# Reordering the value-projection, norm and forget-gate prologue, with the gate transposes and scan moved into the attention phase

A Trainium2 kernel in Tile, reviewed for correctness before it was run.

## The reference

~~~python
import jax, jax.numpy as jnp
from jax import lax
import numpy as np
D_MODEL = 1024
BATCH = 1
SEQ = 1024
DEPTH = 1
CHUNK = 64
N_MEM = 256
HEAD_DIM = 64
D_MIX = D_MODEL
FOX_HEADS = D_MIX // 2 // HEAD_DIM
CHK_HEADS = D_MIX // 2 // HEAD_DIM
D_FOX = FOX_HEADS * HEAD_DIM
D_CHK = CHK_HEADS * HEAD_DIM
LEFT_CHUNKS = 8
BAND = (LEFT_CHUNKS + 1) * CHUNK
MAX_REL = 128
N_REL = 2 * MAX_REL + 1
Q_BLOCK = 128
MEM_HEADS = 4
MEM_HEAD_DIM = D_MODEL // MEM_HEADS
D_FF = 4 * D_MODEL
EPS = 1e-6
D_IN = 3 * D_FOX + FOX_HEADS + 3 * D_CHK
kernel_name = 'hybrid_fox_chunkrel_memxattn_block'
def rmsnorm(x, g):
    xf = x.astype(jnp.float32)
    y = xf * lax.rsqrt(jnp.mean(xf * xf, axis=-1, keepdims=True) + EPS) * g.astype(jnp.float32)
    return y.astype(x.dtype)
def forgetting_attention(q, k, v, f_logit):
    S = q.shape[1]
    Dh = q.shape[-1]
    scale = Dh ** -0.5
    logf = jax.nn.log_sigmoid(f_logit.astype(jnp.float32))
    c = jnp.cumsum(logf, axis=1).transpose(0, 2, 1)
    pos = jnp.arange(S)
    outs = []
    for i in range(S // Q_BLOCK):
        q0, q1 = i * Q_BLOCK, (i + 1) * Q_BLOCK
        qb = q[:, q0:q1]
        kb = k[:, :q1]
        vb = v[:, :q1]
        logits = jnp.einsum('bqhd,bkhd->bhqk', qb, kb).astype(jnp.float32) * scale
        logits = logits + c[:, :, q0:q1, None] - c[:, :, None, :q1]
        causal = pos[q0:q1, None] >= pos[None, :q1]
        logits = jnp.where(causal[None, None], logits, -jnp.inf)
        p = jax.nn.softmax(logits, axis=-1).astype(v.dtype)
        outs.append(jnp.einsum('bhqk,bkhd->bqhd', p, vb))
    return jnp.concatenate(outs, axis=1)
def _rel_index():
    i = np.arange(CHUNK)[:, None]
    m = np.arange(BAND)[None, :]
    rel = i + LEFT_CHUNKS * CHUNK - m
    return np.clip(rel, -MAX_REL, MAX_REL) + MAX_REL
def chunked_relpos_attention(q, k, v, rel_table):
    B, S, H, Dh = q.shape
    NC = S // CHUNK
    scale = Dh ** -0.5
    qc = q.reshape(B, NC, CHUNK, H, Dh)
    pad = ((0, 0), (LEFT_CHUNKS * CHUNK, 0), (0, 0), (0, 0))
    kp = jnp.pad(k, pad).reshape(B, NC + LEFT_CHUNKS, CHUNK, H, Dh)
    vp = jnp.pad(v, pad).reshape(B, NC + LEFT_CHUNKS, CHUNK, H, Dh)
    kband = jnp.concatenate([kp[:, j:j + NC] for j in range(LEFT_CHUNKS + 1)], axis=2)
    vband = jnp.concatenate([vp[:, j:j + NC] for j in range(LEFT_CHUNKS + 1)], axis=2)
    bias = rel_table.astype(jnp.float32)[:, _rel_index()]
    key_pos = jnp.arange(NC)[:, None] * CHUNK + jnp.arange(BAND)[None, :] - LEFT_CHUNKS * CHUNK
    valid = key_pos >= 0
    logits = jnp.einsum('bcqhd,bckhd->bhcqk', qc, kband).astype(jnp.float32) * scale
    logits = logits + bias[None, :, None]
    logits = jnp.where(valid[None, None, :, None, :], logits, -jnp.inf)
    p = jax.nn.softmax(logits, axis=-1).astype(v.dtype)
    out = jnp.einsum('bhcqk,bckhd->bcqhd', p, vband)
    return out.reshape(B, S, H, Dh)
def memory_cross_attention(h, mem_n, w_mq, w_mk, w_mv, w_mo):
    B, S, _ = h.shape
    M = mem_n.shape[1]
    q = (h @ w_mq).reshape(B, S, MEM_HEADS, MEM_HEAD_DIM)
    k = (mem_n @ w_mk).reshape(B, M, MEM_HEADS, MEM_HEAD_DIM)
    v = (mem_n @ w_mv).reshape(B, M, MEM_HEADS, MEM_HEAD_DIM)
    logits = jnp.einsum('bshd,bmhd->bhsm', q, k).astype(jnp.float32) * (MEM_HEAD_DIM ** -0.5)
    p = jax.nn.softmax(logits, axis=-1).astype(v.dtype)
    o = jnp.einsum('bhsm,bmhd->bshd', p, v).reshape(B, S, D_MODEL)
    return o @ w_mo
def setup_inputs(seed: int = 0) -> dict:
    key = jax.random.key(seed)
    ks = jax.random.split(key, 24)
    f32 = jnp.float32
    def w(k, shape, fan_in):
        return jax.random.normal(k, shape, f32) * fan_in ** -0.5
    def gain(k, n):
        return 1.0 + 0.05 * jax.random.normal(k, (DEPTH, n), f32)
    return {
        'x': jax.random.normal(ks[0], (BATCH, SEQ, D_MODEL), f32),
        'mem': jax.random.normal(ks[1], (BATCH, N_MEM, D_MODEL), f32),
        'w_in': w(ks[2], (DEPTH, D_MODEL, D_IN), D_MODEL),
        'b_fgt': 3.0 + 0.1 * jax.random.normal(ks[3], (DEPTH, FOX_HEADS), f32),
        'rel_bias': 0.2 * jax.random.normal(ks[4], (DEPTH, CHK_HEADS, N_REL), f32),
        'g_fox_out': gain(ks[5], D_FOX),
        'g_chk_out': gain(ks[6], D_CHK),
        'w_out': w(ks[7], (DEPTH, D_MIX, D_MODEL), D_MIX),
        'g_mix_pre': gain(ks[8], D_MODEL),
        'g_mix_post': gain(ks[9], D_MODEL),
        'g_mem_kv': gain(ks[10], D_MODEL),
        'w_mq': w(ks[11], (DEPTH, D_MODEL, D_MODEL), D_MODEL),
        'w_mk': w(ks[12], (DEPTH, D_MODEL, D_MODEL), D_MODEL),
        'w_mv': w(ks[13], (DEPTH, D_MODEL, D_MODEL), D_MODEL),
        'w_mo': w(ks[14], (DEPTH, D_MODEL, D_MODEL), D_MODEL),
        'g_mem_pre': gain(ks[15], D_MODEL),
        'g_mem_post': gain(ks[16], D_MODEL),
        'w_ff1': w(ks[17], (DEPTH, D_MODEL, D_FF), D_MODEL),
        'w_ff2': w(ks[18], (DEPTH, D_FF, D_MODEL), D_FF),
        'g_ff_pre': gain(ks[19], D_MODEL),
        'g_ff_post': gain(ks[20], D_MODEL),
    }
def reference(x, mem, w_in, b_fgt, rel_bias, g_fox_out, g_chk_out, w_out, g_mix_pre, g_mix_post,
              g_mem_kv, w_mq, w_mk, w_mv, w_mo, g_mem_pre, g_mem_post,
              w_ff1, w_ff2, g_ff_pre, g_ff_post):
    B, S, _ = x.shape
    for l in range(DEPTH):
        h = rmsnorm(x, g_mix_pre[l])
        proj = h @ w_in[l]
        o0 = 0
        fq = proj[..., o0:o0 + D_FOX]; o0 += D_FOX
        fk = proj[..., o0:o0 + D_FOX]; o0 += D_FOX
        fv = proj[..., o0:o0 + D_FOX]; o0 += D_FOX
        f_logit = proj[..., o0:o0 + FOX_HEADS] + b_fgt[l]; o0 += FOX_HEADS
        cq = proj[..., o0:o0 + D_CHK]; o0 += D_CHK
        ck = proj[..., o0:o0 + D_CHK]; o0 += D_CHK
        cv = proj[..., o0:o0 + D_CHK]
        shp_f = (B, S, FOX_HEADS, HEAD_DIM)
        shp_c = (B, S, CHK_HEADS, HEAD_DIM)
        y_fox = forgetting_attention(fq.reshape(shp_f), fk.reshape(shp_f), fv.reshape(shp_f), f_logit)
        y_chk = chunked_relpos_attention(cq.reshape(shp_c), ck.reshape(shp_c), cv.reshape(shp_c), rel_bias[l])
        y = jnp.concatenate([rmsnorm(y_fox.reshape(B, S, D_FOX), g_fox_out[l]),
                             rmsnorm(y_chk.reshape(B, S, D_CHK), g_chk_out[l])], axis=-1)
        x = x + rmsnorm(y @ w_out[l], g_mix_post[l])
        h = rmsnorm(x, g_mem_pre[l])
        mem_n = rmsnorm(mem, g_mem_kv[l])
        y = memory_cross_attention(h, mem_n, w_mq[l], w_mk[l], w_mv[l], w_mo[l])
        x = x + rmsnorm(y, g_mem_post[l])
        h = rmsnorm(x, g_ff_pre[l])
        y = jnp.square(jax.nn.relu(h @ w_ff1[l])) @ w_ff2[l]
        x = x + rmsnorm(y, g_ff_post[l])
    return x
_drawn_inputs = setup_inputs
def setup_inputs(seed=0):
    import zlib
    import numpy as np
    out = dict(_drawn_inputs(seed))
    spreads = {}
    factors = {}
    for name, (base, spread) in spreads.items():
        noise = np.random.default_rng([zlib.crc32(name.encode()), seed]).standard_normal(out[name].shape)
        drawn = base * np.exp(spread * noise) if base else spread * noise
        out[name] = __import__('jax').numpy.asarray(drawn.astype(out[name].dtype))
    for name, factor in factors.items():
        out[name] = (out[name] * factor).astype(out[name].dtype)
    return out
~~~

## The kernel before

This version passed the check below.

Parts that the change does not touch are left out, as marked.

~~~python
import math
from contextlib import ExitStack
import concourse.bass as bass
import concourse.tile as tile
from concourse import mybir
from concourse.masks import make_identity
F32 = mybir.dt.float32
F32R = mybir.dt.float32r
BF16 = mybir.dt.bfloat16
AF = mybir.ActivationFunctionType
ALU = mybir.AluOpType
PSUM = bass.MemoryType.PSUM
DRAM = bass.MemoryType.DRAM
P = 128
S = 1024
D = 1024
KC = D // P
TB = S // P
HT = 512
NM = 256
FF = 4096
EPS = 1e-6
BIG = 1e30
# ... lines 24 to 35 left out
class Flow:
# ... lines 37 to 41 left out
    def past(self, at):
        return at + 0.2 <= self.now
    def put(self, eng, at, cost, call, then=None, level=0):
        self.count += 1
        self.waiting[eng].append((level, at, self.count, cost, call, then))
    def load(self, at, call, then=None, took=4.5):
        self.put("D", at, 0.55, call, then and (lambda end: then(end + took)))
    def chain(self, at, parts, then=None, level=2):
        if not parts:
            return then and then(at)
# ... lines 52 to 99 left out
def build(ctx, tc, nc, out, t):
    def pool(name, bufs=1, space=None, stack=ctx, **kw):
        if space is not None:
            kw["space"] = space
        return stack.enter_context(tc.tile_pool(name=name, bufs=bufs, reuse_waits="tile", **kw))
# ... lines 105 to 110 left out
    def mm_tile(shape, name, tag="mm"):
        return psp.tile(shape, F32, tag=tag, bufs=2, name=name)
    def u4(name, shape, dt=F32R):
        return up.tile(list(shape), dt, tag="u4", bufs=34, name=name)
# ... lines 115 to 128 left out
    def rstd_of(ss, name):
        r = small.tile([P, 1], F32, tag="rstd", bufs=8, name=name)
# ... lines 131 to 136 left out
    ident = const.tile([P, P], F32, name="ident")
    make_identity(nc, ident)
    mhalf = const.tile([P, 4], F32, name="mhalf")
    nc.vector.memset(mhalf, -0.5)
    o512 = const.tile([P, 1], F32, name="o512")
    nc.vector.memset(o512, 1.0 / 512.0)
    ones = const.tile([P, P], F32, name="ones")
    nc.vector.memset(ones, 1.0)
    bfgt = const.tile([P, 8], F32, name="bfgt")
    gcol = const.tile([P, KC], F32, name="gcol")
    gp = const.tile([P, KC], F32, name="gp")
    rall = const.tile([P, TB], F32, name="rall")
    od = [[[dr.tile([P, HT], F32, name=f"od{k}_{h}{m}") for m in "hl"] for h in range(2)] for k in range(KC)]
    yd = [dr.tile([P, D], F32, name=f"yd{b}") for b in range(TB)]
    x1d = [dr.tile([P, D], F32, name=f"x1d{b}") for b in range(TB)]
    x2d = [dr.tile([P, D], F32, name=f"x2d{b}") for b in range(TB)]
    rd = dr.tile([8, 768], F32, name="rd")
    md = [dr.tile([P, D], F32, name=f"md{b}") for b in range(2)]
    cd = dr.tile([8, S], F32, name="cd")
    p1s = ExitStack()
    p1 = pool("p1", stack=p1s)
    def gain(p, src, name, tag="gbc"):
        g = p.tile([P, D], F32, tag=tag, bufs=2, name=name)
# ... lines 160 to 162 left out
    def bias_rows(part):
        if part == 0:
            rows.extend(p1.tile([8, 768], F32, tag="sp", bufs=5, name=k) for k in ("rrow", "rsrc"))
# ... lines 166 to 171 left out
    fcol = p1.tile([P, TB, 8], F32, tag="fcol", name="fcol")
    ORDER = tuple((kind, pr) for kind in "fc" for pr in range(4))
    HALVES = [(slice(a * 64, a * 64 + 64), slice(64 - a * 64, 128 - a * 64)) for a in range(2)]
# ... lines 175 to 179 left out
    def there(*keys):
        return all(flow.past(seen.get(k, math.inf)) for k in keys)
    def mark(key):
        return lambda at: seen.__setitem__(key, at)
    def raw_tile(name):
        return wp.tile([P, D], F32, tag="wraw", bufs=3, name=name)
# ... lines 186 to 188 left out
    class Stock:
        def __init__(self):
# ... lines 191 to 212 left out
            self.home = {("q", 0): "u4", ("k", 0): "u4", ("wo", 0, 1, 0): "u4", ("wo", 0, 1, 1): "u4", ("wo", 1, 1, 0): "wq", ("wo", 1, 1, 1): "u4"}
            self.home.update({("mk", nb): "u4" for nb in range(1, KC, 2)})
            self.home.update({("mv", nh, kp): "u4" for nh in range(2) for kp in (1, 3)})
            turn = 0
            for b in self.blocks:
                if b[0][0] in ("mq", "mo"):
                    if b[0][:3] == ("mo", 1, 1):
                        self.home[b[0]] = "u4"
                    elif b[0][:2] != ("mo", 1):
                        self.home[b[0]] = ("w", "w", "wq")[turn % 3]
                        turn += 1
            self.raw, self.w, self.turned = {}, {}, 0
            self.to_load, self.to_split = list(self.blocks), []
        def load(self, n=1):
            for _ in range(n):
                key, src, shape = self.to_load.pop(0)
                raw = wp.tile(shape, F32, tag="wraw", bufs=3, name="wraw" + "_".join(map(str, key)))
                nc.sync.dma_start(raw, src)
                self.raw[key] = raw
                self.to_split.append(key)
        def hi(self, key):
            raw, nm = self.raw[key], "_".join(map(str, key))
            home, shape = self.home.get(key, "w"), list(raw.shape)
            if home == "w":
                w = [wp.tile(shape, F32R, tag=x, bufs=2, name=x + nm) for x in ("whi", "wlo")]
            elif home == "wq":
                w = [p2x.tile(shape, F32R, tag="wq", bufs=2, name=x + nm) for x in ("whi", "wlo")]
# ... lines 240 to 250 left out
        def split_now(self, n):
            for _ in range(n):
                key = self.to_split.pop(0)
                self.hi(key)
                for half in range(2):
                    self.lo(key, nc.gpsimd, half)
                seen[key] = 0.0
            seen.update({("raw", key): 0.0 for key in self.to_split})
        def done(self, key):
            home = self.home.get(key, "w")
            for _ in range(1 + (home == "u4")):
                free[home].give(flow.end)
        def pump(self):
            while self.to_load:
                if isinstance(self.to_load[0], str):
                    n = 3 if self.to_load[0] == "norm" else 2
                    if not free["raw"].ready(n):
                        break
                    for _ in range(n):
                        free["raw"].take()
                    (mem_norm if self.to_load.pop(0) == "norm" else mem_loads)()
                    break
                if not free["raw"].ready():
# ... lines 274 to 276 left out
                self.load()
                flow.put("D", flow.now, 0.55, lambda: None, lambda at, k=key: seen.__setitem__(("raw", k), at + 4.2))
            while self.to_split and there(("raw", self.to_split[0])):
                key = self.to_split[0]
# ... lines 281 to 287 left out
                vec = key[0] not in "qkv" and (key[0] != "mk" or key[1] % 2)
                self.turned += 1
                def halves(at, key=key, eng="V" if vec else "G"):
                    e = nc.vector if eng == "V" else nc.gpsimd
                    last = lambda end: (seen.__setitem__(key, end), free["raw"].give(end))
                    if eng == "V":
                        flow.put(eng, at, 1.22, lambda: self.lo(key, e), last, 1)
                    else:
                        flow.put(eng, at, 1.3, lambda: self.lo(key, e, 0), lambda end: flow.put(
                            eng, end, 1.3, lambda: self.lo(key, e, 1), last, 2), 2)
                flow.put("S", flow.now, 1.06, lambda key=key: self.hi(key), halves, 2)
    def forget_gates():
        z, e, l, u = [p1.tile([P, TB, 8], F32, tag="fg", bufs=4, name=f"f{n}") for n in "zelu"]
        ea, la, ua = [p1.tile([8, S], F32, tag="klo", bufs=4, name=f"f{n}a") for n in "elu"]
        vec, act = nc.vector, nc.scalar
        calls = [lambda b=b: vec.tensor_add(z[:, b, :], fcol[:, b, :], bfgt) for b in range(TB)]
        rows_ = lambda: [calls.pop(0)() for _ in range(TB)]
        parts = [
            rows_,
            lambda: vec.tensor_scalar(l, z, -1.0, None, op0=ALU.mult),
            lambda: vec.tensor_tensor(l, l, z, op=ALU.min),
            lambda: act.activation(e, l, AF.Exp),
            lambda: vec.tensor_scalar(u, e, 1.0, None, op0=ALU.add),
            lambda: act.activation(l, u, AF.Ln),
            lambda: vec.scalar_tensor_tensor(e, u, 1.0, e, op0=ALU.subtract, op1=ALU.subtract),
            lambda: act.activation(u, l, AF.Exp, scale=-1.0),
            lambda: vec.tensor_tensor(e, e, u, op=ALU.mult),
            lambda: vec.tensor_sub(e, e, l),
            lambda: vec.scalar_tensor_tensor(e, z, 0.0, e, op0=ALU.min, op1=ALU.add)]
        def turn(g):
            tr = mm_tile([8, 4, P], f"ftr{g}", "s")
            for j in range(4):
                nc.tensor.transpose(tr[:, j, :], e[:, g * 4 + j, :], ident)
            act.activation(ea[:, g * HT:(g + 1) * HT], tr.rearrange("p a b -> p (a b)"), AF.Copy)
        def scan():
            vec.memset(ua, 0.0)
            vec.tensor_tensor_scan(la, ea, ua, 0.0, op0=ALU.add, op1=ALU.add)
        return parts, turn, scan, lambda: nc.sync.dma_start(cd, la)
    bias, qs, kd, kl, vs2, probs, trs, pvs = {}, {}, {}, {}, {}, {}, {}, {}
    heads = [(n, a) for n in range(8) for a in range(2)]
    groups = lambda n: (3, 2, 1, 0) if ORDER[n][0] == "f" else range(4)
    units = [(n, a, g) for n, a in heads for g in groups(n)]
    class Biases:
        def __init__(self):
            self.left = list(heads)
        def pump(self):
            while self.left and free["bias"].ready():
                n, a = self.left[0]
                kind, pr = ORDER[n]
                if kind == "f" and not there("gates"):
                    break
                self.left.pop(0)
                free["bias"].take()
                h = pr * 2 + a
                def load(n=n, a=a, kind=kind, h=h):
                    bt = bias[n, a] = p1.tile([P, S], F32, tag="bias", bufs=2, name=f"bias{kind}{h}")
                    if kind == "f":
                        nc.sync.dma_start(bt, cd[h:h + 1, :].to_broadcast([P, S]))
                    else:
                        row = rd[h:h + 1, :]
# ... lines 348 to 352 left out
                if kind == "f":
                    flow.load(flow.now, load, lambda at, n=n, a=a: (mark(("bias", n, a))(at), mask_block(n, a, TB - 1, at)))
                else:
                    flow.load(flow.now, load, lambda at, n=n, a=a: flow.put(
                        "G", at, 0.3, lambda: edges(bias[n, a]), mark(("bias", n, a))))
    def block_range(kind, i):
        return 0 if kind == "f" else max(0, i - 4)
# ... lines 360 to 365 left out
    def score_steps():
# ... lines 367 to 370 left out
        for n, a in heads:
            kind, pr = ORDER[n]
            h = pr * 2 + a
            for g in groups(n):
                probs[n, a, g] = {}
                for q in (1, 0) if kind == "f" else (0, 1):
# ... lines 377 to 383 left out
                    mn = small.tile([P, 2], F32, tag="mn", bufs=6, name=f"mn{nm}")
                    fresh = g > 1 or not probs[n, a, g]
                    for j, (o, w) in enumerate(pieces):
# ... lines 387 to 392 left out
                        if fresh and not j:
                            free["sp"].take()
                            tile_ = p1.tile([P, S], F32, tag="sp", bufs=5, name=f"sp{nm}")
                        sp = tile_ if g > 1 else tile_[:, q * HT:(q + 1) * HT]
                        ps = mm_tile([P, HT], f"s{nm}{j}", "s")
                        qb = qs[n, a][:, i * P:(i + 1) * P]
                        nc.tensor.matmul(ps[:, :wide], qb, kd[n, a][:, k0 + o:k0 + o + wide], start=True, stop=False)
# ... lines 400 to 407 left out
                        else:
                            sm = small.tile([P, 2], F32, tag="sm", bufs=6, name=f"sm{nm}")
# ... lines 410 to 416 left out
                            def after(at, rest=rest, key=("p", n, a, g, q), end_of_head=end_of_head, kind=kind, i=i):
# ... lines 418 to 420 left out
                                if end_of_head:
                                    free["bias"].give(at)
                                flow.chain(at, rest, mark(key), 0)
                            go = lambda at, w=w, reduce=reduce, after=after: flow.put("V", at, 0.36 + w / 1250, reduce, after)
                            if kind == "f":
# ... lines 426 to 430 left out
            for what, m in (("u4", 2), ("klo", 1)):
                for _ in range(m):
                    free[what].give(flow.end)
        seen["scored"] = flow.end
    def key_steps(n, g):
        kind = ORDER[n][0]
# ... lines 437 to 446 left out
    def turn_steps():
        for n, a, g in units:
            for c, (kbs, slots, dead) in enumerate(key_steps(n, g)):
# ... lines 450 to 457 left out
                ph = p1.tile([P, 4, P], F32R, tag="ph", bufs=2, name=f"ph{nm}")
                pl = p1.tile([P, 4, P], F32R, tag="pl", bufs=2, name=f"pl{nm}")
# ... lines 460 to 475 left out
    def value_steps():
        landed = [all_of(("od", k), 32) for k in range(2)]
        for n, a, g in units:
# ... lines 479 to 482 left out
            for c, (kbs, slots, dead) in enumerate(steps):
                yield (0.48, lambda: there(("t", n, a, g, c), ("v", n, 0), ("v", n, 1))
                       and (c or free["pv"].ready() and free["ot"].ready()))
                if c == 0:
                    free["pv"].take()
                    pv = mm_tile([P, 2, P], f"pv{n}{a}{g}", "pv")
                ph, pl = trs.pop((n, a, g, c))
                full = 1 if dead == [0] else 0
                todo = [(full, ph), (1 - full, ph), (1 - full, pl), (full, pl)]
                for m, (half, x) in enumerate(todo):
# ... lines 493 to 499 left out
                    q0 = slots[k0][1]
                    nc.tensor.matmul(pv[:, q0:q0 + k1 - k0, :], v, x[:, k0:k1, :], start=c == 0 and m == 0,
                                     stop=c + 1 == len(steps) and m == 3, skip_group_check=True)
                free["p"].give(flow.end)
            def leave(pv=pv, kind=kind, nm=f"{n}{a}{g}", a=a, kcol=kcol, g=g, step=1 if kind == "f" else -1):
                box = {}
                def copy():
                    box["t"] = p1.tile([P, 2, P], F32, tag="ot", bufs=3, name=f"ot{nm}")
                    nc.scalar.activation(box["t"][:, :, ::step], pv, AF.Copy)
                def store(at):
                    free["pv"].give(at)
                    done = all_of(("ot", nm), 2, lambda end: (free["ot"].give(end), landed["fc".index(kind)](end)))
                    for m in range(2):
# ... lines 513 to 521 left out
    def all_of(key, m, then=None):
        count = [m, 0.0]
        def one(at):
            count[0] -= 1
            count[1] = max(count[1], at)
            if count[0] == 0:
                seen[key] = count[1]
                if then:
                    then(count[1])
        return one
    def project_steps(what, n, part, ths=(0, 1)):
        kind, pr = ORDER[n]
        u = 3 if what == "v" else 2
        for th in ths:
            cs = slice(th * HT, (th + 1) * HT)
            for kc in range(KC):
                yield (0.681, lambda: kc or there((what, n)) and free["mm"].ready() and
                       (th or free["u4"].ready(u) and (what != "k" or free["klo"].ready(2))))
                if kc == 0:
                    free["mm"].take()
                    if th == 0:
                        for _ in range(u):
                            free["u4"].take()
                        if what == "k":
                            for _ in range(2):
                                free["klo"].take()
                    ps = mm_tile([P, HT], f"{what}{n}_{th}")
                wh, wl = stock.w[what, n]
                mm3(ps, wh[:, kc, :], wl[:, kc, :], hT[th].hi(kc), hT[th].lo(kc), kc == 0, kc == KC - 1)
            if what == "v":
# ... lines 552 to 554 left out
                flow.put("S", flow.end, 0.6, lambda th=th, ps=ps, cs=cs: nc.scalar.activation(vt[n][:, cs], ps, AF.Copy),
                         lambda at, th=th: (free["mm"].give(at), seen.__setitem__(("vt", n, th), at)), 1)
                continue
            if what == "q" and th == 0:
                for a in range(2):
                    qs[n, a] = u4(f"qs{n}{a}", (P, S))
            if what == "k" and th == 0:
                for a in range(2):
                    kd[n, a] = u4(f"kd{n}{a}", (P, S))
                    kl[n, a] = p1.tile([P, S], F32R, tag="klo", bufs=4, name=f"kl{n}{a}")
            both = []
            for a, (own, oth) in enumerate(HALVES):
                def last(at, both=both):
                    both.append(at)
                    if len(both) == 2:
                        free["mm"].give(at)
                if what == "q":
                    pv = ps.rearrange("p (a b) -> p a b", b=P)[:, :, ::1 if kind == "f" else -1]
                    dst = qs[n, a].rearrange("p (a b) -> p a b", b=P)[:, th * 4:th * 4 + 4, :]
                    hi = lambda dst=dst, pv=pv, own=own: nc.scalar.activation(dst[own], pv[own], AF.Copy, scale=-0.125)
                    lo = lambda dst=dst, pv=pv, own=own, oth=oth: nc.vector.scalar_tensor_tensor(
                        dst[oth], pv[own], -0.125, f(dst[own]), op0=ALU.mult, op1=ALU.subtract)
                    flow.put("S", flow.end, 0.6, hi, lambda at, lo=lo, last=last: flow.put(
                        "V", at, 0.7, lo, lambda end: (last(end), part(end)), 1), 1)
                else:
                    d, l = kd[n, a], kl[n, a]
                    hi = lambda d=d, ps=ps, own=own, cs=cs: nc.scalar.activation(d[own, cs], ps[own], AF.Copy)
                    lo = lambda d=d, l=l, ps=ps, own=own, cs=cs: nc.vector.tensor_sub(l[own, cs], ps[own], f(d[own, cs]))
                    copy = lambda x, own=own, oth=oth, cs=cs: nc.sync.dma_start(f(x[oth, cs]), f(x[own, cs]))
                    def then(at, lo=lo, last=last, copy=copy, d=d, l=l):
                        flow.load(at, lambda: copy(d), part, 2.3)
                        flow.put("V", at, 0.7, lo, lambda end: (last(end), flow.load(
                            end, lambda: copy(l), part, 2.3)), 1)
                    flow.put("S", flow.end, 0.6, hi, then, 1)
        if 1 in ths:
            stock.done((what, n))
    vt = {}
    def side_steps():
        for n in range(4, 8):
            for th in range(2):
                yield 0.436, lambda: there(("vt", n, th)) and free["tr"].ready()
                free["tr"].take()
                tr = mm_tile([P, 4, P], f"vtr{n}{th}", "tr")
                for b in range(4):
                    nc.tensor.transpose(tr[:, b, :], vt[n][:, th * HT + b * P:th * HT + (b + 1) * P], ident)
                src = tr.rearrange("p b (a d) -> p b a d", d=64)
                dst = vs2[n][th]
                def lo(at, src=src, dst=dst, key=("v", n, th)):
                    flow.put("V", at, 0.7, lambda: nc.vector.tensor_sub(
                        dst[:, :, :, 64:128], src, f(dst[:, :, :, 0:64])),
                        lambda end: (free["tr"].give(end), seen.__setitem__(key, end)), 1)
                flow.put("S", flow.end, 0.6, lambda src=src, dst=dst: nc.scalar.activation(
                    dst[:, :, :, 0:64], src, AF.Copy), lo, 1)
            free["u4"].give(flow.end)
        mT = Act("mT", NM)
        mem_in.append(mT)
        for k in range(0, KC, 2):
            yield 0.436, lambda: there("mem") and free["tr"].ready() and (k or free["u4"].ready(4))
            free["tr"].take()
            if k == 0:
                for _ in range(4):
                    free["u4"].take()
            tr = mm_tile([P, 2, 2, P], f"tr_mem{k}", "tr")
            for j in range(2):
                for q in range(2):
# ... lines 620 to 623 left out
            def lo(at, src=src, dh=dh, dl=dl, k=k):
                flow.put("V", at, 0.7, lambda: nc.vector.tensor_sub(dl, src, f(dh)),
                         lambda end: (free["tr"].give(end), seen.__setitem__(("mT", k), end)), 1)
            flow.put("S", flow.end, 0.6, lambda src=src, dh=dh: nc.scalar.activation(dh, src, AF.Copy), lo, 1)
        for _ in range(2):
            free["raw"].give(flow.end)
    def mem_norm():
        g = raw_tile("g_mem_kv")
        nc.sync.dma_start(g, t["g_mem_kv"].to_broadcast([P, D]))
        for b in range(2):
            xt = raw_tile(f"mem{b}")
            nc.sync.dma_start(xt, t["mem"][b * P:(b + 1) * P, :])
            r, ss = (small.tile([P, 1], F32, tag=k, bufs=8, name=f"{k}_mem{b}") for k in ("rstd", "ss"))
            def square(xt=xt, ss=ss, b=b):
                junk = p1.tile([P, D], BF16, tag="ph", bufs=2, name=f"junkm{b}")
# ... lines 639 to 643 left out
            store = lambda xt=xt, b=b: nc.sync.dma_start(md[b], xt)
            flow.chain(flow.now + 6 + b, [("S", 1.1, square), ("G", 0.9, root), ("V", 1.3, scale), ("D", 0.55, store)],
                       lambda at, b=b: [free["raw"].give(at) for _ in range(1 + b)] and seen.__setitem__(("md", b), at))
    mem_in = []
    def mem_loads():
        for b in range(2):
            xt = raw_tile(f"memn{b}")
            nc.sync.dma_start(xt, md[b])
            mem_in.append(xt)
        seen["mem"] = flow.now + 6
    def memory_key_steps(keep):
        for nb in range(KC):
            for kc in range(0, KC, 2):
# ... lines 657 to 664 left out
                if kc == 0:
                    free["mm"].take()
                    ps = mm_tile([P, NM], f"mk{nb}")
                for j in range(kc, kc + 2):
                    mm3(ps, wh[:, j, :], wl[:, j, :], mT.hi(j), mT.lo(j), j == 0, j == KC - 1)
            stock.done(("mk", nb))
            flow.put("S", flow.end, 0.4, lambda nb=nb, ps=ps: nc.scalar.activation(km.hi(nb), ps, AF.Copy),
                     lambda at, nb=nb, ps=ps: flow.put("V", at, 0.43, lambda: nc.vector.tensor_sub(
                         km.lo(nb), ps, f(km.hi(nb))), free["mm"].give, 1), 1)
        keep.append(km)
    def memory_value_steps(keep):
        mT = mem_in[2]
        vh, vl = [], []
        for nh, bank in enumerate(("mm", "s")):
            cs = slice(nh * HT, (nh + 1) * HT)
            ps = []
            for kp in range(4):
                for m in range(2):
                    yield 1.362, lambda: there(("mv", nh, kp)) and (kp or m or free[bank].ready(2)) \
                        and (vh or free["u4"].ready(4))
                    if not vh:
# ... lines 686 to 688 left out
                        vl += [u4(f"vm_lo{i}", (P, D)) for i in range(2)]
                        seen["vm"] = flow.now
                    if kp == 0:
                        free[bank].take()
                        ps.append(mm_tile([P, HT], f"mv{nh}{m}", bank))
                    wh, wl = stock.w["mv", nh, kp]
                    ms = slice(m * P, (m + 1) * P)
# ... lines 696 to 706 left out
    gains, ys, h2, h3, xin, outs, qm, pm, pt = {}, {}, {}, {}, {}, {}, {}, {}, {}
    parts = {}
    class Outputs:
        def __init__(self):
# ... lines 711 to 756 left out
    def rstd_steps(g, ths=(0, 1)):
        for th in ths:
# ... lines 759 to 761 left out
            rs = parts["rs", th, g] = small.tile([P, 4], F32, tag="rs4", bufs=4, name=f"rs{th}{g}")
# ... lines 763 to 772 left out
    def square_sum(x, ss, n=1024):
        junk = p2.tile([P, D], BF16, tag="junk", bufs=1, name="junk")
        nc.scalar.activation(junk[:, :n], x, AF.Square, scale=1.0 / 32.0, accum_out=ss)
    def inverse_rms(a, name, b=None):
        r = small.tile([P, 1], F32, tag="rstd", bufs=8, name=name)
# ... lines 778 to 783 left out
    def y_tiles(nm, th):
        for _ in range(4):
            free["u4"].take()
        ys[nm, th] = ([u4(f"y{nm}{th}{b}", (P, D), F32) for b in range(4)],
                      [small.tile([P, 2], F32, tag="ssy", bufs=8, name=f"ss{nm}{th}{b}") for b in range(4)])
    class Rows:
        def __init__(self):
            self.left = [("w", n) for n in range(TB)] + [("m", n) for n in range(4)]
        def pump(self):
            while self.left and free["xt"].ready():
# ... lines 794 to 798 left out
                def load(nm=nm, n=n):
                    xin[nm, n] = p2.tile([P, D], F32, tag="xt", bufs=2, name=f"xt{nm}{n}")
                    nc.sync.dma_start(xin[nm, n], t["x"][n * P:(n + 1) * P, :] if nm == "w" else x1d[n])
                flow.load(flow.now, load, mark(("xt", nm, n)))
    def close_row(nm, n, at, dst, gnext, then):
        y, ss = (x[n % 4] for x in ys[nm, n // 4])
        r = {}
        s2 = small.tile([P, 1], F32, tag="ss", bufs=8, name=f"s2{nm}{n}")
# ... lines 807 to 836 left out
    def y_half(name):
        return p1.tile([P, HT], F32R, tag="klo", bufs=4, name=name)
# ... lines 839 to 914 left out
    def query_steps(th):
        for h in range(4):
            for nb in range(2):
# ... lines 918 to 928 left out
                a = p2x.tile([P, HT], F32R, tag="qh", bufs=4, name=f"qh{th}{h}{nb}")
                b = p2x.tile([P, HT], F32R, tag="ql", bufs=4, name=f"ql{th}{h}{nb}")
# ... lines 931 to 938 left out
    def memory_score_steps():
        for th in range(2):
            for h in range(4):
                for b in range(4):
# ... lines 943 to 951 left out
                    st = small.tile([P, 3], F32, tag="mst", bufs=4, name=f"mst{th}{h}{b}")
                    pr = pm[th, h, b] = p2x.tile([P, NM], F32, tag="mp", bufs=4, name=f"mp{th}{h}{b}")
# ... lines 954 to 966 left out
    def memory_turn_steps():
        for th in range(2):
            for h in range(4):
                for b2 in range(2):
                    yield 0.436, lambda: there(*(("pm", th, h, b2 * 2 + j) for j in range(2))) \
                        and free["tr"].ready() and (b2 or free["pt"].ready())
                    if b2 == 0:
                        free["pt"].take()
                        pt[th, h] = [p2x.tile([P, 2, HT], F32R, tag=k, bufs=1, name=f"{k}{th}{h}") for k in ("ph2", "pl2")]
# ... lines 976 to 1084 left out
    with tc.manual_schedule():
        nc.sync.dma_start(gp, t["g_pre"])
        xf = [[None] * 4 for _ in range(2)]
        WV = ((0, 3), (3, 6), (6, 8)), ((0, 4), (4, 8))
        vraw = [[None] * 3, [None] * 2]
        def load_xt(th, kp, cut=False):
            tag, n = (("klo", 4), ("sp", 5))[th]
            xf[th][kp] = p1.tile([P, 2, HT], F32, tag=tag, bufs=n, name=f"xf{th}{kp}")
            for c in (slice(0, 1), slice(1, 2)) if cut else (slice(0, 2),):
                yield nc.sync.dma_start(xf[th][kp][:, c, :], t["x_t"][th, kp][:, c, :])
        def load_wv(g, i, cut=False):
            a, b = WV[g][i]
            shape = [P, b - a, 264 if g == 0 else 256]
            r = wp.tile(shape, F32, tag="wraw", bufs=3, name=f"wv{g}{i}") if g == 0 else u4(f"wv{g}{i}", shape, F32)
# ... lines 1099 to 1102 left out
        def load_row(b):
            if b % 4 == 3:
                r = u4(f"x_{b}", (P, D), F32)
            else:
                r = p1.tile([P, D], F32, tag="bias" if b % 4 else "sp", bufs=2 if b % 4 else 5, name=f"x_{b}")
            nc.sync.dma_start(r, t["x"][b * P:(b + 1) * P, :])
            xrow.append(r)
        for _ in zip(load_xt(0, 0, True), load_wv(0, 0, True)):
            pass
# ... lines 1112 to 1123 left out
        def wv_split(g, i, eng, cut=False):
# ... lines 1125 to 1127 left out
            else:
                w = [wp.tile(list(raw.shape), F32R, tag=m, bufs=2, name=f"{m}v{g}{i}") for m in ("whi", "wlo")]
# ... lines 1130 to 1136 left out
        hT = [Act(f"hT{h}") for h in range(2)]
        def plain_split(th, kc):
            x, g = xf[th][kc // 2][:, kc % 2, :], gp[:, kc:kc + 1]
            h, l = hT[th].hi(kc), hT[th].lo(kc)
            nc.scalar.activation(h, x, AF.Copy, scale=g)
            nc.vector.scalar_tensor_tensor(l, x, g, f(h), op0=ALU.mult, op1=ALU.subtract)
        ssx = [small.tile([P, 4], F32, tag="ss4", bufs=2, name=f"ss4{th}") for th in range(2)]
        def square(b):
            junk = p1.tile([P, D], BF16, tag="ph", bufs=2, name=f"junk{b}")
            nc.scalar.activation(junk, xrow[b], AF.Square, scale=1.0 / 32.0, accum_out=ssx[b // 4][:, b % 4:b % 4 + 1])
        rt = []
        def root(th):
# ... lines 1149 to 1151 left out
            d = p1.tile([P, 4, P], F32, tag="ph", bufs=2, name=f"diag{th}")
# ... lines 1153 to 1155 left out
        def spread(th, d, tag):
            ps = mm_tile([P, HT], f"rt{th}", tag)
            nc.tensor.matmul(ps, ones, d.rearrange("p a b -> p (a b)"), start=True, stop=True)
            r = p1.tile([P, HT], F32, tag="pl", bufs=2, name=f"rt{th}")
            nc.scalar.activation(r, ps, AF.Copy)
            rt.append(r)
        def norm(th, kc):
            x = xf[th][kc // 2][:, kc % 2, :]
            nc.vector.scalar_tensor_tensor(x, x, gp[:, kc:kc + 1], rt[th], op0=ALU.mult, op1=ALU.mult)
# ... lines 1165 to 1169 left out
        def value_banks(g, th):
            tags = (("mm", "s"), ("tr", "pv"))[g]
            n = 264 if g == 0 else 256
            return [mm_tile([P, n], f"v{g}{th}{b}", tags[b // 2]) for b in range(4)]
        def value_part(banks, th, w, kcs):
            for kc in kcs:
                for b in range(4):
                    c = slice(b * P, (b + 1) * P)
                    mm3(banks[b], hT[th].hi(kc, c), hT[th].lo(kc, c), *w[kc], kc == 0, kc == KC - 1)
        def values_out(g, th, banks):
            for b in range(4):
# ... lines 1181 to 1187 left out
                nc.vector.scalar_tensor_tensor(vs[g][kb // 2][:, kb % 2, :, 64:128], src, r, f(dh),
                                               op0=ALU.mult, op1=ALU.subtract)
        w0, rest = wv_split(0, 0, nc.vector, True)
        plain_split(0, 0)
        rest()
        for kc in range(1, 3):
            plain_split(0, kc)
        w0 += wv_split(0, 1, nc.vector)
        for kc in range(3, 6):
            plain_split(0, kc)
        w0 += wv_split(0, 2, nc.vector)
        for kc in range(6, 8):
            plain_split(0, kc)
        V = value_banks(0, 0)
        value_part(V, 0, w0, range(KC))
        w1 = wv_split(1, 0, nc.gpsimd)
        w1 += wv_split(1, 1, nc.gpsimd)
        for b in range(4):
            square(b)
        for b in range(4, 8):
            load_row(b)
        nc.sync.dma_start(bfgt, t["b_fgt"].to_broadcast([P, 8]))
        nc.sync.dma_start(gcol, t["g_heads"])
        stock.load(3)
        W = value_banks(1, 0)
        value_part(W, 0, w1, range(KC))
        d = root(0)
        values_out(0, 0, V)
        for kc in range(8):
            plain_split(1, kc)
        V = value_banks(0, 1)
        value_part(V, 1, w0, range(4))
        values_out(1, 0, W)
        spread(0, d, "pv")
        value_part(V, 1, w0, range(4, 8))
        for b in range(4, 8):
            square(b)
        for kc in range(KC):
            norm(0, kc)
        d = root(1)
        for kc in range(KC):
            norm_split(0, kc)
        W = value_banks(1, 1)
        value_part(W, 1, w1, range(3))
        gparts, turn, scan, gate_store = forget_gates()
        values_out(0, 1, V)
        spread(1, d, "s")
        value_part(W, 1, w1, range(3, 6))
        for call in gparts[:4]:
            call()
        stock.split_now(2)
        for kc in range(4):
            norm(1, kc)
        for call in gparts[4:6]:
            call()
        for kc in range(4, KC):
            norm(1, kc)
        for call in gparts[6:]:
            call()
        for g in range(2):
            turn(g)
        value_part(W, 1, w1, range(6, 8))
        for kc in range(4):
            norm_split(1, kc)
        scan()
        for kc in range(4, KC):
            norm_split(1, kc)
        values_out(1, 1, W)
        bias_rows(0)
        bias_rows(1)
        seen["gates"] = 11.0
        flow.put("D", 7.0, 0.55, gate_store, None, -1)
        flow.put("D", 14.0, 0.55, lambda: nc.sync.dma_start(rd, rows[0]))
        flow.free.update(V=7.0, S=4.0)
        km, vmh, vml = attention_phase()
    p1s.close()
    p2s = ExitStack()
    p2 = pool("p2", stack=p2s)
    p2xs = ExitStack()
    p2x = pool("p2x", stack=p2xs)
    with tc.manual_schedule():
        free["wq"].give(flow.now)
        for key, src in (("mix", "g_mix_post"), ("mem", "g_mem_pre")):
            gains[key] = gain(p2, t[src], src)
        flow.pumps[1] = Rows().pump
        flow.run([memory_out_steps(), memory_turn_steps(), memory_score_steps(), rstd_steps(1, (1,)), second_rows(),
# ... lines 1274 to 1279 left out
    NP = FF // (2 * P)
    AHEAD = 7
    gd = [[dr.tile([P, 2, HT], F32, name=f"gd{i}_{k}") for k in range(NP // 2)] for i in range(7)]
    p1d = [dr.tile([P, 2, HT], F32, name=f"p1d{j}") for j in range(AHEAD)]
# ... lines 1284 to 1286 left out
    def t2(name):
        if region[0]:
            return pr.tile([P, HT], F32, tag="t2", bufs=9, name=name)
        return pf.tile([P, HT], F32, tag="t2", bufs=11, name=name)
    banks = [0]
    def bank(name, tag=None):
        if tag is None:
            tag = ("mm", "s", "tr", "pv")[banks[0] % 4]
            banks[0] += 1
        return mm_tile([P, HT], name, tag)
    class Block:
        def __init__(self, name, tiles=None):
# ... lines 1299 to 1304 left out
    def raw_w(src, name):
        raw = wp.tile([P, D], F32, tag="wraw", bufs=3, name=name)
        nc.sync.dma_start(raw, src)
        return raw
    class HiLo:
        def __init__(self, raw, n, p, tag, bufs, name):
            self.raw = raw
            self.hi = p.tile([P, n], F32R, tag=f"{tag}hi", bufs=bufs, name=f"{tag}hi_{name}")
            self.lo = p.tile([P, n], F32R, tag=f"{tag}lo", bufs=bufs, name=f"{tag}lo_{name}")
# ... lines 1314 to 1357 left out
    EARLY = 3
    xf = {}
    for i in range(4):
        for a in range(2):
            xf[i, a] = pr.tile([P, HT], F32, tag="xf", bufs=8, name=f"xf{i}{a}")
# ... lines 1363 to 1368 left out
    XT = {n: [None, None, None, None] for n in ("T2", "T1", "T3", "T4", "B22")}
    class Turn:
        def __init__(self, a, i):
            self.a, self.i = a, i
        def turn(self):
            a, self.src = self.a, []
            for kp in (self.i, self.i + 2):
# ... lines 1376 to 1412 left out
    def residual_in(b):
        xts[b] = p2.tile([P, D], F32, tag="xt", bufs=2, name=f"xth3{4 + b}")
# ... lines 1415 to 1419 left out
    def row_sum(b):
        nc.vector.scalar_tensor_tensor(xts[b], y[b], rx[b], xts[b], op0=ALU.mult, op1=ALU.add)
        nc.sync.dma_start(x2d[4 + b], xts[b])
        s2 = small.tile([P, 1], F32, tag="ss", bufs=8, name=f"s2h3{4 + b}")
# ... lines 1424 to 1471 left out
    class Weights:
# ... lines 1473 to 1482 left out
        def sums(self, eng=nc.gpsimd):
            j, (r0, r1) = self.j, (self.raw[0], self.raw[1])
            sc = pw.tile([P, D], F32, tag="sc", bufs=1, name=f"sc{j}")
# ... lines 1486 to 1489 left out
        def sum4(self, eng=nc.gpsimd):
            sd = pw.tile([P, HT], F32, tag="sd", bufs=1, name=f"sd{self.j}")
# ... lines 1492 to 1539 left out
    NK = NP // 2
# ... lines 1541 to 1549 left out
    def fetch(s):
        n, k = steps[s]
        i, name = order[n]
        ra = wp.tile([P, D], F32, tag="wraw", bufs=3, name=f"ra{s}")
# ... lines 1554 to 1559 left out
    def prepare(s):
# ... lines 1561 to 1565 left out
        else:
            ah, al = [wp.tile([P, D], F32R, tag=m, bufs=2, name=f"{m}f{s}") for m in ("whi", "wlo")]
            bh, bl = [pws[s % 3].tile([P, D], F32R, tag=f"v{s % 3}{m}", bufs=1, name=f"v{m}f{s}")
# ... lines 1569 to 1588 left out
    with manual:
# ... lines 1590 to 1669 left out
        def squares(b, nh, apart=False):
            y = yc[b][:, nh * HT:(nh + 1) * HT]
            if b not in ssf:
                ssf[b] = small.tile([P, 2], F32, tag="ssf", bufs=8, name=f"sf{b}")
            junk = pw.tile([P, HT], BF16, tag="sd", bufs=1, name=f"jf{b}{nh}")
# ... lines 1675 to 1682 left out
        def inverse(b):
            r = rf[b] = small.tile([P, 1], F32, tag="rstd", bufs=8, name=f"rf{b}")
# ... lines 1685 to 1737 left out
        gfin = pw.tile([P, D], F32, tag="sc", bufs=1, name="gfin")
        nc.sync.dma_start(gfin, t["g_ff_post"].to_broadcast([P, D]))
        X = Y = None
        for n in range(7):
            if n in (0, 6):
                X = four(f"fx{n}", ("mm", "s"))
            elif n in (1, 3):
                Y = four(f"fy{n}", ("tr", "pv"))
# ... lines 1746 to 1811 left out
def kernel(**inputs):
# ... lines 1813 to 1816 left out
    t = {n: nc.dram_tensor(f"in_{n}", v.shape, F32, kind="ExternalInput").ap() for n, v in arrays.items()}
    out = nc.dram_tensor("out_y", (S, D), F32, kind="ExternalOutput").ap()
# ... lines 1819 to 1823 left out
~~~

## The change

The change tightens the opening of the kernel so that TensorE idles less while row norms are computed. The rstd broadcasts now sit earlier in the value-projection matmuls, and squares, norms and splits are interleaved with them in smaller groups. The forget-gate transposes, PSUM evacuation, scan and store leave the prologue. They become the first side step of the attention phase, in the "tr" banks, and the "gates" mark now comes from the actual store.

~~~diff
--- before.py
+++ after.py
@@ -313,17 +313,20 @@
             lambda: act.activation(u, l, AF.Exp, scale=-1.0),
             lambda: vec.tensor_tensor(e, e, u, op=ALU.mult),
             lambda: vec.tensor_sub(e, e, l),
             lambda: vec.scalar_tensor_tensor(e, z, 0.0, e, op0=ALU.min, op1=ALU.add)]
+        trs_ = []
         def turn(g):
-            tr = mm_tile([8, 4, P], f"ftr{g}", "s")
+            tr = mm_tile([8, 4, P], f"ftr{g}", "tr")
             for j in range(4):
                 nc.tensor.transpose(tr[:, j, :], e[:, g * 4 + j, :], ident)
-            act.activation(ea[:, g * HT:(g + 1) * HT], tr.rearrange("p a b -> p (a b)"), AF.Copy)
+            trs_.append(tr)
+        def out(g):
+            act.activation(ea[:, g * HT:(g + 1) * HT], trs_[g].rearrange("p a b -> p (a b)"), AF.Copy)
         def scan():
             vec.memset(ua, 0.0)
             vec.tensor_tensor_scan(la, ea, ua, 0.0, op0=ALU.add, op1=ALU.add)
-        return parts, turn, scan, lambda: nc.sync.dma_start(cd, la)
+        return parts, (turn, out), scan, lambda: nc.sync.dma_start(cd, la)
     bias, qs, kd, kl, vs2, probs, trs, pvs = {}, {}, {}, {}, {}, {}, {}, {}
     heads = [(n, a) for n in range(8) for a in range(2)]
     groups = lambda n: (3, 2, 1, 0) if ORDER[n][0] == "f" else range(4)
     units = [(n, a, g) for n, a in heads for g in groups(n)]
@@ -589,8 +592,18 @@
         if 1 in ths:
             stock.done((what, n))
     vt = {}
     def side_steps():
+        yield 0.87, lambda: flow.now > 5.0 and free["tr"].ready(2)
+        turn, out = gate_turn
+        for g in range(2):
+            free["tr"].take()
+            turn(g)
+        def turned(at):
+            for _ in range(2):
+                free["tr"].give(at)
+            flow.chain(at, [("V", 3.2, gate_scan), ("D", 0.55, gate_store)], mark("gates"), -1)
+        flow.chain(flow.end, [("S", 0.6, lambda: out(0)), ("S", 0.6, lambda: out(1))], turned, -1)
         for n in range(4, 8):
             for th in range(2):
                 yield 0.436, lambda: there(("vt", n, th)) and free["tr"].ready()
                 free["tr"].take()
@@ -1209,57 +1222,63 @@
         nc.sync.dma_start(bfgt, t["b_fgt"].to_broadcast([P, 8]))
         nc.sync.dma_start(gcol, t["g_heads"])
         stock.load(3)
         W = value_banks(1, 0)
-        value_part(W, 0, w1, range(KC))
+        value_part(W, 0, w1, range(5))
         d = root(0)
         values_out(0, 0, V)
-        for kc in range(8):
+        spread(0, d, "s")
+        value_part(W, 0, w1, range(5, 8))
+        for kc in range(4):
             plain_split(1, kc)
         V = value_banks(0, 1)
-        value_part(V, 1, w0, range(4))
+        value_part(V, 1, w0, range(5))
+        for kc in range(4, 8):
+            plain_split(1, kc)
+        for b in range(4, 6):
+            square(b)
+        for kc in range(2):
+            norm(0, kc)
         values_out(1, 0, W)
-        spread(0, d, "pv")
-        value_part(V, 1, w0, range(4, 8))
-        for b in range(4, 8):
+        for b in range(6, 8):
             square(b)
-        for kc in range(KC):
+        for kc in range(2, 6):
             norm(0, kc)
         d = root(1)
+        spread(1, d, "pv")
+        value_part(V, 1, w0, range(5, 8))
+        for kc in range(6, KC):
+            norm(0, kc)
         for kc in range(KC):
             norm_split(0, kc)
         W = value_banks(1, 1)
-        value_part(W, 1, w1, range(3))
-        gparts, turn, scan, gate_store = forget_gates()
+        value_part(W, 1, w1, range(KC))
+        gparts, gate_turn, gate_scan, gate_store = forget_gates()
         values_out(0, 1, V)
-        spread(1, d, "s")
-        value_part(W, 1, w1, range(3, 6))
         for call in gparts[:4]:
             call()
         stock.split_now(2)
-        for kc in range(4):
+        for kc in range(3):
             norm(1, kc)
         for call in gparts[4:6]:
             call()
-        for kc in range(4, KC):
+        for kc in range(3, 6):
             norm(1, kc)
-        for call in gparts[6:]:
+        for call in gparts[6:8]:
             call()
-        for g in range(2):
-            turn(g)
-        value_part(W, 1, w1, range(6, 8))
-        for kc in range(4):
+        for kc in range(6, KC):
+            norm(1, kc)
+        for kc in range(2):
             norm_split(1, kc)
-        scan()
-        for kc in range(4, KC):
+        for call in gparts[8:]:
+            call()
+        for kc in range(2, KC):
             norm_split(1, kc)
         values_out(1, 1, W)
         bias_rows(0)
         bias_rows(1)
-        seen["gates"] = 11.0
-        flow.put("D", 7.0, 0.55, gate_store, None, -1)
         flow.put("D", 14.0, 0.55, lambda: nc.sync.dma_start(rd, rows[0]))
-        flow.free.update(V=7.0, S=4.0)
+        flow.free.update(V=5.0, S=3.0)
         km, vmh, vml = attention_phase()
     p1s.close()
     p2s = ExitStack()
     p2 = pool("p2", stack=p2s)
~~~

## The check

The check is the build for the chip, then a run in the instruction-level simulator with its race detector on. The run must end, and the outputs must be finite and agree with the reference within bounds. The ways it can end:

A. it passes
B. a data race: two accesses to the same memory (SBUF, PSUM or DRAM) that nothing orders, a PSUM bank conflict among them
C. a semaphore race: a wait that different increments can meet, or an increment or clear that is not ordered with a wait and can change what the wait sees
D. deadlock or hang: instructions wait on each other for ever, whether the build finds the cycle, the simulator stops, or the run times out
E. NaN or inf turns up in an output or on the way
F. wrong values: finite, but they differ from the reference by more than the check allows
G. a read of memory that was never written or still holds another tile's data, or an access out of bounds
H. the build refuses the kernel: no space, an operand or instruction that the hardware rules do not allow, or a check of the builder such as low-precision accumulation
I. the chip stops the program with an error

## The review, before the run

**hT[1], plain split against value matmuls (least trust).** `plain_split(1, kc)` writes `hT[1].hi(kc)` and `.lo(kc)` on ScalarE and VectorE. `value_part(V, 1, w0, kcs)` reads both through `mm3(banks[b], hT[th].hi(kc, c), hT[th].lo(kc, c), ...)`.

- The old code split all eight chunks before the first `value_part(V, 1, ...)`.
- The new code runs `for kc in range(4): plain_split(1, kc)`, then `value_part(V, 1, w0, range(5))`, and only afterwards `for kc in range(4, 8): plain_split(1, kc)`.
- The splits give chunks 0, 1, 2 and 3. The matmuls read chunks 0 to 4, so chunk 4 is read for all four row blocks before any instruction has written it.
- Tile takes dependencies from program order. The later split is therefore a WAR successor of this read, not its producer, and no semaphore can repair it.
- `Act("mT", NM)` accounts for four u4 tiles. By that measure a 512-wide Act keeps two chunks per [128, 1024] tile, or one chunk's hi and lo. Either way the tile holding chunk 4 has had no write at all, so it has no slot yet, or a slot with nothing of its own in it.
- The matching `range(5)` for W on th=0 is sound, because `plain_split(0, 0..7)` ran much earlier.

If the build lets this through, the simulator either refuses the bytes or feeds NaN into V. The build may instead stop on a tile that has no slot.

**PSUM slots.** There are four tags with two banks each.
- V(0,0) holds mm and s. `values_out(0, 0, V)` precedes `spread(0, d, "s")`, and the next V takes s after the ScalarE copy. Safe.
- W(1,0) holds tr and pv. `values_out(1, 0, W)` precedes `spread(1, d, "pv")`, and W(1,1) follows. Safe.
- Each spread interrupts an open accumulation group, but in another bank. The Trainium skill's PSUM page says a starting matmul clears written bits only in its own bank and quadrants, so the partial sums survive.

**Engine order.** `spread(1)` on TensorE waits for root(1). That waits for squares 6 and 7, which sit behind `values_out(1, 0, W)`. W's last matmuls are issued earlier, so there is no cycle.

**rt, rall, ph and pl.** `rt` is appended in the order 0, 1, and both fit in the two pl slots. The junk and diag tiles rotate through two ph slots, and each diag is consumed by its spread. Each `values_out` follows its own root. Safe.

**In-place norm and renewed hT.** `norm(0, ...)` follows all plain splits of th=0 and the spread. `norm_split(0)` follows the last W read of hT[0]. For th=1, `value_part(W, 1, w1, range(KC))` precedes `norm_split(1)`. Safe.

**Gate chain.** Slices `[:4]`, `[4:6]`, `[6:8]` and `[8:]` cover all eleven parts in order, and fcol is complete after `values_out(0, 1, V)`. `gate_turn`, `gate_scan` and `gate_store` are bound before the attention phase runs. Two tr banks are taken and two given back. The local `out` in `side_steps` shadows nothing used there.

**klo slots.** `ea`, `ua` and `la` are now first written inside the attention phase, without a `free["klo"].take()`. Four slots serve these three and the `kl` tiles. If q of pair 0 is projected first (16 × 0.681 ≈ 10.9 µs), `kl` appears near 16 µs and the scan ends near 11 µs, so they fit. If k came first, two kl tiles plus three gate tiles would need five slots, and kl could not be freed before the gates. The run order is not shown, so some deadlock risk stays.

**DRAM cd.** The bias loads follow the store through the "gates" mark, and Tile tracks the tile. Safe.

Chances: A 0.03, B 0.02, C 0.01, D 0.11, E 0.05, F 0.03, G 0.65, H 0.09, I 0.01.

Forecast: G

## The result

The version read memory that it had not written, or went out of bounds.

~~~text
RuntimeError: Attempt to read data for sbuf tensor hT1_hi2_208 (id: 50) accessed memory that's uninitialized
~~~

## The repair

A later version passed the same check. Against the failing version:

~~~diff
--- before.py
+++ after.py
@@ -1225,21 +1225,22 @@
         W = value_banks(1, 0)
         value_part(W, 0, w1, range(5))
         d = root(0)
         values_out(0, 0, V)
         spread(0, d, "s")
         value_part(W, 0, w1, range(5, 8))
         for kc in range(4):
             plain_split(1, kc)
         V = value_banks(0, 1)
-        value_part(V, 1, w0, range(5))
+        value_part(V, 1, w0, range(4))
         for kc in range(4, 8):
             plain_split(1, kc)
+        value_part(V, 1, w0, range(4, 5))
         for b in range(4, 6):
             square(b)
         for kc in range(2):
             norm(0, kc)
         values_out(1, 0, W)
         for b in range(6, 8):
             square(b)
         for kc in range(2, 6):
             norm(0, kc)
~~~

## Why

The fault is a split of one loop that does not match the split of the loop consuming it. The failing version writes the second half's activations with these lines:

`for kc in range(4):` / `plain_split(1, kc)`

It then reads them with `value_part(V, 1, w0, range(5))`, and only afterwards comes `for kc in range(4, 8):` / `plain_split(1, kc)`. The first loop writes chunks 0, 1, 2 and 3. The matmuls read chunks 0, 1, 2, 3 and 4.

`value_part` runs `kc` in the outer loop and the four row blocks `b` in the inner one. Chunks 0 to 3 account for 4 × 4 = 16 calls of `mm3`, all on written data. The seventeenth call has `kc` = 4 and `b` = 0. It takes `hT[th].hi(kc, c)` and `hT[th].lo(kc, c)` with `th` = 1, and nothing above it in the code has written either.

The message names `hT1_hi2_208`, which fits this chunk. `hT` is built by `Act(f"hT{h}")`, so the prefix is half 1's high part. The body of `Act` is left out, but the "u4" tiles shown hold 1024 elements per partition and a chunk here is 512 wide. If `Act` uses such tiles, two chunks fill one, and index 2 holds chunks 4 and 5. The first four splits then fill indices 0 and 1 and leave index 2 unwritten.

Dependency tracking could not help. It follows the order in which the code writes the instructions, and there the read of chunk 4 comes before its write. The later `plain_split(1, 4)` can only be made to wait until that read is done.

The matching cut for the first half, `value_part(W, 0, w1, range(5))`, is sound. All eight `plain_split(0, kc)` stand far above it. On the second half, a five-chunk read stands between two four-chunk splits.

The repair has two lines. `range(5)` becomes `range(4)`, so the early matmuls use exactly the chunks already split. `value_part(V, 1, w0, range(4, 5))` is added after the second split loop, so chunk 4 is multiplied once it has been written. The existing `value_part(V, 1, w0, range(5, 8))` still finishes the sum.

The three calls together cover chunks 0 to 7 once each. The flags `kc == 0` and `kc == KC - 1` still fall on the first and last chunk of each bank's group. Both lines are needed: the first alone would drop chunk 4 from the sum (not run). This cures the fault, because every read of `hT[1]` by these calls now follows its write, and the repaired version passed the whole check. The repair touches nothing else, so the other moves of the change, the gate chain among them, stayed as they were in a version that passed.

## On a chip

Yes, by the code: at chunk 4 the matmuls would use whatever bytes lay in that part of SBUF, and no later line recomputes the product, so the second half's group-0 projection results would be wrong. Nothing shown ran this version on a chip, so the size of the error and any reported status are unknown.

## The review in hindsight

The forecast was right, and so was the cause. The deciding step was to set the chunks written beside the chunks read: "The splits give chunks 0, 1, 2 and 3. The matmuls read chunks 0 to 4". The review also explained why no semaphore could repair the order, and it separated this cut from the sound `range(5)` on the first half.

It left open whether `Act` keeps two chunks per tile or "one chunk's hi and lo". The index 2 in the message fits two chunks of one part per tile.

The largest doubt beside the fault was the count of "klo" slots, the one point where the review says that some deadlock risk stays; it gave deadlock 0.11. The repaired version keeps that gate chain and passed, so the doubt did not come true. The review rested it on a run order it could not see, and said so.

## What to carry to other kernels

When a producer loop and a consumer loop are cut into pieces and interleaved, write down the index range each piece covers and check at every consumer that the ranges produced above it contain its own. A cut that is safe for one half need not be safe for the other: here five chunks were fine on the half that was fully split and wrong on the half where only four had been. Automatic dependency tracking follows code order, so it cannot make a read wait for a write that stands below it.
